# A change to a kernel

A Trainium2 kernel in raw Bass. Each change is traced through the code before it is run; then its result is given, and at the end why.

## The inputs

From the reference program:

~~~python
D_MODEL = 2048
BATCH = 1
SEQ = 256
DEPTH = 2
DEC_BATCH = 8
DEC_SEQ = 8
PAST_LEN = 2048
PAGE_SIZE = 128
N_EVEN = (DEPTH + 1) // 2
N_ODD = DEPTH // 2
ATTN_HEADS = 16
KV_HEADS = 4
HEAD_DIM = 64
GQA_GROUP = ATTN_HEADS // KV_HEADS
ATTN_WIDTH = ATTN_HEADS * HEAD_DIM
KV_WIDTH = KV_HEADS * HEAD_DIM
WINDOW = 128
HGRN_DK = 128
HGRN_DV = 128
HGRN_HEADS = (D_MODEL // 2) // HGRN_DK
HGRN_WIDTH = HGRN_HEADS * HGRN_DK
HGRN_VWIDTH = HGRN_HEADS * HGRN_DV
HGRN_CHUNK = 64
CONV_WIDTH = D_MODEL
CONV_K = 3
EVEN_IN = 2 * ATTN_WIDTH + 2 * KV_WIDTH + 2 * HGRN_WIDTH + 2 * HGRN_VWIDTH
EVEN_MIX = ATTN_WIDTH + HGRN_VWIDTH
ODD_IN = 4 * CONV_WIDTH
RMS_EPS = 1e-6
MASK_VALUE = -1e30
MIN_FORGET = 1e-20
kernel_name = 'hybrid_swa_hgrn2_shortconv_step'
_drawn_inputs = setup_inputs
def setup_inputs(seed: int = 0) -> dict:
    key = jax.random.key(seed)
    k = jax.random.split(key, 21)
    f32 = jnp.float32
    def nrm(kk, shape, scale):
        return jax.random.normal(kk, shape, f32) * scale
    return {
        'x_prompt': nrm(k[0], (BATCH, SEQ, D_MODEL), 1.0),
        'x_sample': nrm(k[1], (DEC_BATCH, DEC_SEQ, D_MODEL), 1.0),
        'cache_k': nrm(k[2], (N_EVEN, DEC_BATCH, WINDOW, KV_HEADS, HEAD_DIM), 1.0),
        'cache_v': nrm(k[3], (N_EVEN, DEC_BATCH, WINDOW, KV_HEADS, HEAD_DIM), 1.0),
        'state_hgrn': nrm(k[4], (N_EVEN, DEC_BATCH, HGRN_HEADS, HGRN_DK, HGRN_DV), 0.5),
        'state_conv': nrm(k[5], (N_ODD, DEC_BATCH, CONV_K - 1, CONV_WIDTH), 1.0),
        'c_prompt': nrm(k[6], (BATCH, D_MODEL), 1.0),
        'c_sample': nrm(k[7], (DEC_BATCH, D_MODEL), 1.0),
        'norm_w': 1.0 + nrm(k[8], (DEPTH, D_MODEL), 0.02),
        'ada_w': nrm(k[9], (DEPTH, D_MODEL, 3 * D_MODEL), 0.5 * D_MODEL ** -0.5),
        'ada_b': nrm(k[10], (DEPTH, 3 * D_MODEL), 0.02),
        'even_w_in': nrm(k[11], (N_EVEN, D_MODEL, EVEN_IN), D_MODEL ** -0.5),
        'even_w_out': nrm(k[12], (N_EVEN, EVEN_MIX, D_MODEL), EVEN_MIX ** -0.5),
        'q_norm_w': 1.0 + nrm(k[13], (N_EVEN, HEAD_DIM), 0.02),
        'k_norm_w': 1.0 + nrm(k[14], (N_EVEN, HEAD_DIM), 0.02),
        'attn_sinks': nrm(k[15], (N_EVEN, ATTN_HEADS), 0.5),
        'hgrn_lb_logits': nrm(k[16], (N_EVEN, HGRN_WIDTH), 0.5),
        'hgrn_norm_w': 1.0 + nrm(k[17], (N_EVEN, HGRN_DV), 0.02),
        'odd_w_in': nrm(k[18], (N_ODD, D_MODEL, ODD_IN), D_MODEL ** -0.5),
        'odd_conv_w': nrm(k[19], (N_ODD, CONV_K, CONV_WIDTH), CONV_K ** -0.5),
        'odd_w_out': nrm(k[20], (N_ODD, CONV_WIDTH, D_MODEL), CONV_WIDTH ** -0.5),
    }
def setup_inputs(seed=0):
    import zlib
    import numpy as np
    out = dict(_drawn_inputs(seed))
    spreads = {}
    factors = {'q_norm_w': 42.924, 'k_norm_w': 8.572, 'attn_sinks': 64.0, 'hgrn_norm_w': 24.144}
    for name, (base, spread) in spreads.items():
        noise = np.random.default_rng([zlib.crc32(name.encode()), seed]).standard_normal(out[name].shape)
        drawn = base * np.exp(spread * noise) if base else spread * noise
        out[name] = __import__('jax').numpy.asarray(drawn.astype(out[name].dtype))
    for name, factor in factors.items():
        out[name] = (out[name] * factor).astype(out[name].dtype)
    return out
~~~

## The kernel

This version passes the check below. Parts that the changes do not touch are left out, as marked.

~~~python
from contextlib import ExitStack
import concourse.bass as bass
from concourse import mybir
F32 = mybir.dt.float32
F32R = mybir.dt.float32r
ALU = mybir.AluOpType
ACT = mybir.ActivationFunctionType
AX = mybir.AxisListType
ds = bass.ds
P = 128
D = 2048
KC = D // P
SEQ, NB, NJ = 256, 8, 8
NS = NB * NJ
T = SEQ + NS
NSEQ = 1 + NB
UC = 256
QK = 4
HEADS, KVH, HD, WIN = 16, 4, 64, 128
HH, DK = 8, 128
# ... lines 21 to 24 left out
U_MID, U_ZA, U_ZB, U_OUT0, U_IN1, U_OUT1 = 8, 18, 22, 26, 34, 66
U_END = 74
C_Q, C_K, C_V, C_END = 0, 8, 10, 60
TQB, TS, TKB, TI = [18, 20, 28, 16], [12, 22, 30, 8], [14, 24, 32, 10], [16, 26, 34, 12]
# ... lines 29 to 31 left out
C_Y = 20
# ... lines 33 to 35 left out
NE = 4 * NA
BOFF = 2 * NA - NA // 2
ADA_COL = [g // 2 + 8 * (g % 2) for g in range(GA)]
ADA_AT = [0, 3, 6, 8, 10, 12, 14, 16, 16]
MID = [(U, q) for U in range(U_MID, U_OUT0) for q in range(4)] + [
    (U_OUT0 + u, q) for u, q in ((0, 0), (0, 1), (1, 0), (1, 1), (0, 2), (0, 3), (1, 2), (1, 3))]
N0, N1 = NE, NE + len(MID)
# ... lines 43 to 48 stand in the diff
    def __init__(self, eng, sem):
        self.eng, self.sem, self.n, self.reg, self.per = eng, sem, 0, None, 0
    def __call__(self, ins):
        ins.then_inc(self.sem, 1)
        self.n += 1
        return ins
    def settle(self):
        self.eng.wait_ge(self.sem, self.n if self.reg is None else self.reg * self.per + self.n)
    def enter(self, reg, per):
        self.reg, self.per, self.start = reg, per, self.n
    def leave(self, times):
        assert self.n - self.start == self.per, (self.n - self.start, self.per)
        self.n = self.start + self.per * times
        self.reg = None
def hybrid_step_kernel(nc, a, o):
    ctx = ExitStack()
    def sem(name):
        return ctx.enter_context(nc.semaphore(name))
    at = [16512]
    def sb(name, shape, dt=F32, where=None):
        size = 4
        for n in shape[1:]:
            size *= n
        size = (size + 31) // 32 * 32
        if where is None:
            where = at[0]
            at[0] += size
        return nc.alloc_sbuf_tensor_at(name, shape, dt, offset=where)
    raw = sb("raw", [P, 4, QK, UC])
    wh = sb("wh", [P, 4, QK, UC], F32R)
    o_wl = at[0]
    wl = sb("wl", [P, 4, QK, UC], F32R)
    adaw2 = sb("adaw2", [P, 4, QK, UC], F32, o_wl)
    o_adaw = at[0]
    adaw = sb("adaw", [P, 4, QK, UC])
    o_h = at[0]
    hh = sb("hh", [P, KC, T], F32R)
    hl = sb("hl", [P, KC, T], F32R)
    o_acts = at[0]
    acts = sb("acts", [P, C_END, T])
    yh = sb("yh", [P, KC, T], F32R, o_acts + C_Y * T * 4)
    yl = sb("yl", [P, KC, T], F32R, o_acts + (C_Y + KC) * T * 4)
    ident = sb("ident", [P, P])
    ones = sb("ones", [P, P])
    blk = sb("blk", [P, P])
    sel = sb("sel", [P, NSEQ])
    place = sb("place", [P, 32])
    seqm = sb("seqm", [NS, NB // 2])
    rmask = sb("rmask", [P, T])
    lmask = sb("lmask", [P, NL + 1, 64])
    pmask = sb("pmask", [P, 384])
# ... lines 100 to 105 stand in the diff
    s1 = sb("s1", [P, KC, NSEQ])
    adas = sb("adas", [P, UC])
    sct = sb("sct", [P, KC, 2 * NB])
    sinkp = sb("sinkp", [P, HEADS])
    sinks = sb("sinks", [P, 1])
    lb = sb("lb", [P, 4, HH])
    stmp = sb("stmp", [P, 2 * NS])
    o_work = at[0]
    norm = sb("norm", [P, 1280])
    soft = sb("soft", [P, 1280])
    assert at[0] <= nc.sbuf_usable_end, at[0]
# ... lines 117 to 124 left out
    def cols(c0, n, w, rows=P):
        return acts[0:rows, c0:c0 + (n * w + T - 1) // T, :].rearrange("p c t -> p (c t)")[:, 0:n * w].rearrange(
            "p (n w) -> p n w", n=n)
    xnat = cols(0, 3, D)
    cnat = cols(20, 1, D, NSEQ)
    scnat = cols(28, 1, D, 2 * NB)
# ... lines 131 to 134 left out
    def scratch(name, shape, off):
        return sb(name, shape, F32, o_h + 4 * off)
    def temp(name, shape, off):
        return sb(name, shape, F32, o_acts + C_TMP * T * 4 + off)
    def work(a, b):
        return sb(f"work{a}", [P, b - a], F32, o_work + 4 * a)
# ... lines 141 to 161 left out
    vz = sb("vz", [NS, NB // 2, P], F32, o_smask)
    osq = work(0, 320)
    om = work(1280, 1920)[:, :].rearrange("p (a t) -> p a t", a=2)
    orow = work(1920, 2560)
    xspill = nc.dram_tensor("xspill", [P, KC * T], F32, kind="Internal").ap()
    bank = [ctx.enter_context(nc.psum_tensor(f"bank{n}", [P, 512], F32)) for n in range(4)]
    pproj = ctx.enter_context(nc.psum_tensor("pproj", [P, 4, 512], F32))
# ... lines 169 to 174 stand in the diff
    h_sq, xc_new, lb_exp = sem("squared"), sem("x1_written"), sem("lb_exp")
    hp_out = sem("prompt_state_stored")
    bank_free = [sem("bank_free0"), sem("bank_free1")]
    h_hi, h_ready, hb_ready = sem("h_hi"), sem("h_ready"), sem("hb_ready")
    ada_used, ada_out, ada_sel, mod_done = (sem(x) for x in ("ada_used", "ada_out", "ada_sel", "mod_done"))
# ... lines 180 to 194 left out
        sem(x) for x in ("job_scores", "job_max", "job_exp", "job_probs", "job_pT", "job_pT_sb", "job_out", "job_gated"))
    g_f, g_ln, g_d, g_e, g_w, g_vt, g_vsb, g_kt, g_ksb = (
        sem(x) for x in ("hg_f", "hg_ln", "hg_diff", "hg_exp", "hg_weighted", "hg_vT", "hg_v", "hg_kT", "hg_k"))
    g_sc, g_st, g_u, g_s, g_o, g_osq, g_sum, g_ms, g_y, g_g, g_x = (
        sem(x) for x in ("hg_scores", "hg_masked", "hg_update", "hg_state", "hg_out", "hg_outsq", "hg_sum", "hg_mean",
                         "hg_rsqrt", "hg_gated", "hg_samples"))
# ... lines 201 to 212 left out
    w_in1, w_out1 = wview(a["odd_w_in"][0]), wview(a["odd_w_out"][0])
    w_ada = [wview(a["ada_w"][n]) for n in range(2)]
# ... lines 215 to 228 left out
    def loop(eng, n, body, *steps):
        if n == 1:
            body(0)
            return
        with eng.Fori(0, n) as i:
            for s, per in steps:
                s.enter(i, per)
            body(i)
        for s, _ in steps:
            s.leave(n)
# ... lines 239 to 248 left out
    def hgrn_store(pool, h):
        pool.wait_ge(g_s, 4 * h + 4)
        pool.dma_start(o["sh_p"][0, 0, h], sst[:, 3]).then_inc(hp_out, 16)
# ... lines 252 to 255 left out
    def _(sp):
        sp.dma_start(cnat[0:1, 0, :], a["c_prompt"]).then_inc(s_cin, 16)
        sp.dma_start(cnat[1:NSEQ, 0, :], a["c_sample"]).then_inc(s_cin, 16)
        sp.dma_start(vnat1[:, 0, :], a["ada_b"].rearrange("l (c p) -> (l c) p", p=P)).then_inc(s_vec, 16)
        sp.dma_start(vnat2[0:32, 0, :], a["norm_w"].rearrange("l (c p) -> (l c) p", p=P)).then_inc(s_vec, 16)
        sp.dma_start(vnat2[32:80, 0, :], a["odd_conv_w"].rearrange("l i (c p) -> (l i c) p", p=P)).then_inc(s_vec, 16)
        sp.dma_start(vnat2[80:88, 0, :], a["hgrn_lb_logits"].rearrange("l (c p) -> (l c) p", p=P)).then_inc(s_vec, 16)
        for n, name in ((0, "q_norm_w"), (1, "k_norm_w")):
            for half in range(2):
                sp.dma_start(vnat2[88 + n:89 + n, 0, 64 * half:64 * half + 64], a[name]).then_inc(s_vec, 16)
        sp.dma_start(vnat2[90:91, 0, :], a["hgrn_norm_w"]).then_inc(s_vec, 16)
        sp.dma_start(scnat[:, 0, :], a["state_conv"].rearrange("l b r d -> (l b r) d")).then_inc(s_scin, 16)
        def load_ada(G, col, layer):
            for s in range(4):
                sp.wait_ge(ada_used, 4 * G - 3 + s)
                sp.dma_start(adaw[:, s], w_ada[layer][:, QK * s:QK * s + QK, ds(col, UC)]).then_inc(s_aq[s], 16)
        def load_ada_chunk(cc):
            G, s = divmod(cc, 4)
            if G in (2, 3, 4):
                sp.wait_ge(ada_used, 4 * (G - 2) + s + 1)
            elif G > 4:
                sp.wait_ge(ada_used, 4 * (G - 1) + s + 1)
            buf, landed = (adaw2, s_aq2) if G in (1, 3) else (adaw, s_aq)
            sp.dma_start(buf[:, s], w_ada[0][:, QK * s:QK * s + QK, ds(ADA_COL[G] * UC, UC)]).then_inc(landed[s], 16)
        def load_early(n):
            u, kq = n % NA, n // NA
            if n >= 4:
                sp.wait_ge(lo_ready, n - 3)
            sp.dma_start(raw[:, n % 4], w_in0[:, QK * kq:QK * kq + QK, ds(early[u][1], UC)]).then_inc(s_wq[n % 4], 16)
        def load_unit(U, w, col, wait=True):
            for q in range(4):
                if wait:
                    sp.wait_ge(lo_ready, 4 * U + q - 3)
                sp.dma_start(raw[:, q], w[:, QK * q:QK * q + QK, ds(col, UC)]).then_inc(s_wq[q], 16)
        for t in range(2):
            sp.dma_start(xnat[:, t, :], a["x_prompt"][0, t * P:(t + 1) * P, :]).then_inc(s_xin, 16)
        sp.dma_start(xnat[0:NS, 2, :], a["x_sample"].rearrange("b j d -> (b j) d")).then_inc(s_xin, 16)
# ... lines 293 to 302 left out
        for n in range(N0, N0 + 3):
            U, q = MID[n - N0]
            sp.wait_ge(lo_ready, n - 3)
            name, m = UNITS[U - U_MID]
            sp.dma_start(raw[:, n % 4], w_in0[:, QK * q:QK * q + QK, ds(mid_cols[name] + m * UC, UC)])\
                .then_inc(s_wq[n % 4], 16)
        for n in range(N0 + 3, N1):
# ... lines 310 to 315 stand in the diff
                src = w_in0[:, QK * q:QK * q + QK, ds(mid_cols[name] + m * UC, UC)]
            else:
                src = w_out0[:, QK * q:QK * q + QK, ds((U - U_OUT0) * UC, UC)]
            sp.dma_start(raw[:, n % 4], src).then_inc(s_wq[n % 4], 16)
        def out0(i):
            for p in range(2):
# ... lines 322 to 337 stand in the diff
        loop(sp, 4, out1)
    @block.gpsimd
    def _(pool):
        g = nc.gpsimd
# ... lines 342 to 350 left out
        st(g.memset(cond[:], 0.0))
        st(g.memset(sel[:], 0.0))
        for j in range(4):
            select(sel[:], [[-1, NSEQ]], -32 * j, 1, ALU.not_equal, 1.0)
# ... lines 355 to 376 left out
        for l, h in enumerate(LEVELS):
# ... lines 378 to 398 left out
        pool.wait_ge(h_ready, KC)
# ... lines 400 to 435 left out
        pool.wait_ge(h_ready, KC + HH)
# ... lines 437 to 439 left out
        def conv_state_out(i):
            pool.wait_ge(e_cso, i + 1)
            pool.dma_start(o["sc_p"][0, 0][:, ds(i * UC, UC)], csn[0:2]).then_inc(stored, 16)
            pool.dma_start(o["sc_s"][0].rearrange("b r d -> (b r) d")[:, ds(i * UC, UC)], csn[32:48]).then_inc(stored, 16)
        loop(pool, 8, conv_state_out)
        for u in range(8):
            pool.wait_ge(f_e, u + 1)
            c = slice(u * UC, u * UC + UC)
# ... lines 448 to 452 left out
        pool.wait_ge(hs_out, 16 * HH)
        pool.wait_ge(hp_out, 16 * HH)
        pool.wait_ge(kv_out, 16 * 18)
        pool.wait_ge(passthru, 32)
# ... lines 457 to 471 stand in the diff
                        mm(out, wh[:, q, k, cs], opl[:, kk, :], start=False, stop=False)
                        last = mm(out, wl[:, q, k, cs], oph[:, kk, :], start=False, stop=(kk == KC - 1))
                last.then_inc(quarter_used, 1)
        def mid_quarter(n):
            U, q = MID[n - N0]
            if q == 0:
                pe.wait_ge(bank_free[U % 2], BOFF + U // 2)
            pe.wait_ge(lo_ready, n + 1)
            if U >= U_OUT0:
                pe.wait_ge(h_ready, KC + QK * q + QK)
            for m in range(2):
                out = pproj[:, 2 * (U % 2) + m, 0:T]
                cs = slice(m * P, m * P + P)
                for k in range(QK):
                    kk = QK * q + k
                    mm(out, wh[:, n % 4, k, cs], hh[:, kk, :], start=(kk == 0), stop=False)
# ... lines 488 to 497 stand in the diff
                last.then_inc(ada_used, 1)
        def ada_chunk(cc):
            G, s = divmod(cc, 4)
            if G and s == 0:
                pe.wait_ge(ada_out, G)
            buf = adaw2 if G in (1, 3) else adaw
            pe.wait_ge(s_aq2[s] if G in (1, 3) else s_aq[s], 16 * (1 + G // 2) if G < 4 else 16 * (G - 1))
            for j in range(4):
                last = mm(bank[0][32 * j:32 * j + 32, 0:UC], cond[:, QK * s + j, :], buf[:, s, j, :],
                          start=(s == 0), stop=(s == 3), skip_group_check=True)
            last.then_inc(ada_used, 1)
        def ada_first(G):
            for s in range(4):
                ada_chunk(4 * G + s)
        def early_quarter(n):
# ... lines 513 to 515 left out
            pe.wait_ge(lo_ready, n + 1)
            for m in range(2):
                out = pproj[:, 2 * (n % 2) + m, 0:T]
                cs = slice(m * P, m * P + P)
                for k in range(QK):
                    kk = QK * kq + k
                    if m == 0 and k % 2 == 0:
                        pe.wait_ge(h_ready, kk + 2)
                    mm(out, wh[:, n % 4, k, cs], hh[:, kk, :], start=(k == 0), stop=False)
# ... lines 525 to 536 stand in the diff
        pe.wait_ge(s_cin, 32)
        for c in range(KC):
            last = tr(bank[0][:, NSEQ * c:NSEQ * c + NSEQ], cnat[0:NSEQ, 0, c * P:c * P + P], ident[0:NSEQ, 0:NSEQ])
        last.then_inc(s_tp, 1)
        pe.wait_ge(s_vec, 16 * 9)
# ... lines 542 to 561 left out
        ada_select(0, first=True)
        ada_first(1)
        def norm_sum(layer):
# ... lines 565 to 569 left out
            mm(bank[2][:, 0:T], ones[:], ssq, start=True, stop=True).then_inc(ss_sum, 1)
        pe.wait_ge(consts, 2)
        pe.wait_ge(xc_act, KC)
        mm(bank[3][:, 0:WIN], rep8[:], m8[:, 0, 0:WIN], start=True, stop=True).then_inc(s_tp, 1)
        pe.wait_ge(s_tpe, 4)
        mm(bank[3][:, 0:512], rep8[:], m8[:, 0, WIN:WIN + 512], start=True, stop=True).then_inc(s_tp, 1)
# ... lines 576 to 588 left out
        def kv_rows(t):
            if t == 0:
                pe.wait_ge(mod_done, GA)
# ... lines 592 to 610 left out
        def scores(j):
# ... lines 612 to 617 left out
            if j < 4:
                for e in range(2):
                    b = 2 * j + e
                    for kv in range(KVH):
                        kc, rows = kv // 2, slice(64 * (kv % 2), 64 * (kv % 2) + 64)
# ... lines 623 to 626 left out
            else:
# ... lines 628 to 630 left out
                kv, rows = hd // 4, slice(64 * (hd % 2), 64 * (hd % 2) + 64)
# ... lines 632 to 651 left out
        def outputs(j):
# ... lines 653 to 658 left out
            if j >= 4:
                hd = j - 4
                rows, vs = slice(64 * (hd % 2), 64 * (hd % 2) + 64), slice(64 * (hd // 4), 64 * (hd // 4) + 64)
# ... lines 662 to 685 left out
        def hgrn_scores(h):
# ... lines 687 to 693 left out
            kk, qq = head_tile(TKB, h), head_tile(TQB, h)
# ... lines 695 to 703 left out
        def square_sum(h):
            pe.wait_ge(g_osq, h + 1)
            pe.wait_ge(g_x, h + 1)
            mm(bank[3][:, 0:T], ones[:], osq[:], start=True, stop=True).then_inc(g_sum, 1)
# ... lines 708 to 717 left out
        def prompt_updates(h):
            pe.wait_ge(g_m, h + 1)
            pe.wait_ge(g_ksb, h + 1)
            for half in range(2):
                rows = slice(64 * half, 64 * half + 64)
# ... lines 723 to 727 left out
        def sample_scores(h):
            pe.wait_ge(g_m, h + 1)
            WS = hbuf[:, NL * SEQ:NL * SEQ + 3 * NS].rearrange("p (l t) -> p l t", l=3)
            kk, qq = head_tile(TKB, h), head_tile(TQB, h)
            for l in range(3):
                mm(bank[1][0:64, 64 * l:64 * l + 64], WS[:, l, :], WS[:, l, :], start=True, stop=True)
            mm(bank[1][0:64, 192:256], kk[:, SEQ:T], qq[:, SEQ:T], start=True, stop=True).then_inc(g_sc2, 1)
# ... lines 735 to 743 left out
        def sample_updates(h):
# ... lines 745 to 748 left out
            mm(bank[1][:, :], ken[32:64, 2, :], vz[32:64, :, :], start=True, stop=True).then_inc(g_u, 1)
        def head_outputs(h):
# ... lines 751 to 753 left out
            for c in range(4):
                rows, t = slice(64 * (c % 2), 64 * (c % 2) + 64), c // 2
# ... lines 756 to 759 left out
                mm(out, vn[rows, t, :], s_t[rows, t, :], start=(c == 0), stop=True).then_inc(g_o, 1)
            pe.wait_ge(g_o, 6 * h + 4)
            mm(bank[2][:, SEQ:T], vn[0:NS, 2, :], s_t[0:NS, 2, :], start=True, stop=False).then_inc(g_o, 1)
# ... lines 763 to 766 left out
        def spread_root(h):
# ... lines 768 to 770 left out
            if h >= 3:
                pe.wait_ge(g_y, h - 2)
# ... lines 773 to 808 left out
        for n in range(NE):
# ... lines 810 to 814 left out
            if n < NE - NA:
                for g in ada_done(n % NA):
                    ada_select(4 * (n // NA + 1) + g)
            side(n)
        for n in range(N0, N1):
            U, q = MID[n - N0]
# ... lines 821 to 850 stand in the diff
                pe.wait_ge(f_e, u)
            for m in range(2):
                for t in range(3):
                    r = P if t < 2 else NS
                    last = tr(bank[t][0:r, m * P:m * P + P], xo[par][:, m, t * P:t * P + r], ident[:])
            last.then_inc(f_t, 1)
        def out1(i):
            first = isinstance(i, int) and i == 0
            for p in range(2):
                unit((i + U_OUT1 // 2, i * 2 + U_OUT1 + p), p, yh, yl, 3 * KC)
                if not (first and p == 0):
                    y_rows(2 * i + p - 1, 1 - p)
        out1(0)
        with pe.Fori(1, 3) as i:
# ... lines 865 to 868 left out
    def _(act):
        A = nc.scalar.activation
        st = Steps(act, act_s)
        def split_hi(U, q):
            act.wait_ge(s_wq[q], 16 * U + 16)
# ... lines 874 to 880 stand in the diff
            if evac:
# ... lines 882 to 888 stand in the diff
            if n >= 4:
                act.wait_ge(quarter_used, n - 3)
            A(wh[:, n % 4], raw[:, n % 4], ACT.Copy).then_inc(hi_ready, 1)
        def first_partial(n):
            act.wait_ge(quarter_used, n + 1)
# ... lines 894 to 904 stand in the diff
        A(vecs[:, 0:187], bank[1][:, 0:187], ACT.Copy).then_inc(vecs_done, 1)
        act.wait_ge(s_tp, 3)
        A(sct[:], bank[2][:, 0:256].rearrange("p (c r) -> p c r", c=KC), ACT.Copy).then_inc(s_tpe, 3)
        for c in range(KC):
# ... lines 909 to 913 left out
            A(acts[:, C_X0 + c, :], ps, ACT.Copy).then_inc(xc_act, 1)
            if c == KC // 2 - 1:
                ada_evac(0, True)
        ada_evac(1)
        act.wait_ge(s_tp, 4 + KC)
        A(smask[:, 0:WIN], bank[3][:, 0:WIN], ACT.Copy).then_inc(s_tpe, 1)
        act.wait_ge(s_tp, 5 + KC)
        A(smask[:, WIN:WIN + 512], bank[3][:, 0:512], ACT.Copy).then_inc(s_tpe, 1)
# ... lines 922 to 928 left out
        def modulate(layer, j, par):
            n = KC // 2 * layer + j + 1
            h = hbs[par]
            act.wait_ge(h_nrm, n)
            for e in range(2):
                sh = mods[:, ds(48 * layer + 2 * j + e, 1), 0:1].rearrange("p c s -> p (c s)")
                s1c = s1[:, ds(2 * j + e, 1), 0:1].rearrange("p c s -> p (c s)")
# ... lines 936 to 939 left out
            A(hh[:, ds(2 * j, 2), :], h, ACT.Copy).then_inc(h_hi, 1)
        def head_squares(x, s):
            if not (isinstance(s, int) and s == 0):
# ... lines 943 to 948 left out
        def rows_out(t):
# ... lines 950 to 953 left out
            A(vnat[0:r, t, :], ps[0:r, 256:512], ACT.Copy).then_inc(t_sb, 1)
# ... lines 955 to 965 left out
        def scaled(j):
            act.wait_ge(j_rs, j + 1)
            c, pj, nm = edge(j), p4[:, j % 4, :], stmp[:, 8 * (j % 4):8 * (j % 4) + 8]
            A(pj[:, c:PW], pj[:, c:PW], ACT.Copy, scale=nm[:, 5:6]).then_inc(j_p, 1)
        def probs_out(j):
# ... lines 971 to 974 left out
            if j >= 4:
                A(pt[:, 0:384], ps[:, 0:384], ACT.Copy).then_inc(j_ptsb, 1)
            else:
                A(pt[:, 0:256], ps[:, 0:256], ACT.Copy)
                A(pt[0:NS, 256:512], ps[0:NS, 256:512], ACT.Copy).then_inc(j_ptsb, 1)
        def prompt_out(j):
            act.wait_ge(j_o, j + 1)
            hd = j - 4
            rows = slice(64 * (hd % 2), 64 * (hd % 2) + 64)
            A(acts[rows, C_Q + hd // 2, 0:SEQ], bank[3][rows, 0:SEQ], ACT.Copy).then_inc(j_g, 1)
# ... lines 985 to 1000 left out
        def evacuate(U):
# ... lines 1002 to 1004 left out
            if name == "qb":
                if n == 3:
                    act.wait_ge(g_vt, 2)
                A(pair_tiles(TQB, n), ps, ACT.Copy, scale=float(DK) ** -0.5).then_inc(bank_free[U % 2], 1)
            elif name == "i":
# ... lines 1010 to 1012 left out
                A(pair_tiles(TI, n), ps, ACT.Copy).then_inc(bank_free[U % 2], 1)
# ... lines 1014 to 1031 left out
        def rows_of_v(h):
# ... lines 1033 to 1039 left out
            A(vn[0:NS, 2, :], bank[1][0:NS, 256:384], ACT.Copy).then_inc(g_vsb, 1)
        def rows_of_k(h):
# ... lines 1042 to 1045 left out
            A(ken[0:NS, 2, :], bank[3][0:NS, 256:384], ACT.Copy).then_inc(g_ksb, 1)
        def sample_rows(h):
# ... lines 1048 to 1050 left out
            A(onat[:], bank[3][:, 0:256].rearrange("p (e v) -> p e v", e=2), ACT.Copy).then_inc(g_onsb, 1)
# ... lines 1052 to 1061 left out
        def head_mean(h):
            act.wait_ge(g_sum, h + 1)
            g = slice(32 * (h % 4), 32 * (h % 4) + 32)
            A(om[g, h // 4, :], bank[3][g, 0:T], ACT.Copy).then_inc(g_ms, 1)
# ... lines 1066 to 1107 left out
        def x1_squares(u):
            act.wait_ge(xc_new, u + 1)
            A(hb, acts[:, ds(C_X1 + 2 * u, 2), :], ACT.Square).then_inc(h_sq, 1)
# ... lines 1111 to 1114 left out
        ada_evac(2)
        modulate(0, 0, 0)
        ada_evac(3)
# ... lines 1118 to 1120 left out
        for n in range(NE):
# ... lines 1122 to 1124 left out
            if n < NE - NA:
                for g in ada_done(jn):
                    ada_evac(4 * sg + g)
# ... lines 1128 to 1131 left out
        for n in range(N0, N1):
            split_early(n + 3)
            if n == N0 + 1:
                forget_gates(0)
            U = (n - N0) // 4 + U_MID - 1
            if n % 4 == 0 and U_MID <= U < U_OUT0:
# ... lines 1138 to 1143 stand in the diff
                    act.wait_ge(z_done, k + 1)
                    act.wait_ge(quarter_used, n)
                    A(hh[:, 2 * k:2 * k + 2, :], acts[:, 2 * k:2 * k + 2, :], ACT.Copy).then_inc(h_hi, 1)
            if n == 101:
                act.wait_ge(g_rt, 1)
                rsqrt(orow[:], om.rearrange("p a t -> p (a t)")).then_inc(g_rt, 1)
            if n in (104, 105, 106):
                for h in range(3 * (n - 104), min(HH, 3 * (n - 103))):
                    act.wait_ge(g_y, h + 1)
                    act.wait_ge(quarter_used, 103 + h // 4)
                    A(hh[:, HH + h, :], head_tile(TQB, h), ACT.Copy).then_inc(h_hi, 1)
            if n == N1 - 1:
                x1_squares(0)
        split_early(N1 + 3)
# ... lines 1158 to 1172 stand in the diff
                def evac():
                    if k == 0:
                        act.wait_ge(bank_free[1], BOFF + U_IN1 // 2 + 2 * i - 1)
                        A(u_sb, ps, ACT.Copy).then_inc(bank_free[0], 1)
                    elif k == 3:
                        act.wait_ge(h_ready, 3 * KC + 2 * i)
                        A(sz, ps, ACT.Sigmoid).then_inc(e_z, 1)
                around(U, evac)
                if k == 3:
                    for m in range(2):
                        act.wait_ge(e_y, 2 * i + m + 1)
                        A(yh[:, ds(2 * i + m, 1), :], gc[:, m:m + 1, :], ACT.Copy).then_inc(e_yh, 1)
            act.wait_ge(e_cst, i + 1)
# ... lines 1186 to 1192 stand in the diff
                r = P if t < 2 else NS
                last = A(ynat[0:r, t, ds(u * UC, UC)], bank[t][0:r, 0:UC], ACT.Copy)
            last.then_inc(f_e, 1)
        def out1(i):
            first, last = (isinstance(i, int) and i == n for n in (0, 3))
            for p in range(2):
                more = not (last and p == 1)
                for q in range(3 if more else 0):
                    split_hi(U_OUT1 + 2 * i + p + 1, q)
                if not (first and p == 0):
                    y_rows(2 * i + p - 1)
                if more:
                    split_hi(U_OUT1 + 2 * i + p + 1, 3)
        out1(0)
        with act.Fori(1, 3) as i:
# ... lines 1208 to 1211 left out
    def _(dve):
        V = nc.vector
        st = Steps(dve, dve_s)
        tt, tsc, stt = V.tensor_tensor, V.tensor_scalar, V.scalar_tensor_tensor
# ... lines 1216 to 1222 stand in the diff
            if evac:
                dve.wait_ge(quarter_used, 4 * U + 4)
# ... lines 1225 to 1231 stand in the diff
            if n < 4:
                dve.wait_ge(ada_used, 16)
            tt(wl[:, n % 4], raw[:, n % 4], wh[:, n % 4].bitcast(F32), ALU.subtract).then_inc(lo_ready, 1)
        def add_partial(n):
# ... lines 1236 to 1243 left out
        def mod_first(G):
            dve.wait_ge(ada_sel, G + 1)
            c = 2 * ADA_COL[G]
            tt(mods[:, c:c + 2, :], bank[1][:, 0:2 * NSEQ].rearrange("p (m s) -> p m s", m=2),
               adab[:, c:c + 2][:, :, None].to_broadcast([P, 2, NSEQ]), ALU.add).then_inc(mod_done, 1)
        def mod_out(G, ps=bank[1]):
            dve.wait_ge(ada_sel, G + 1)
            tt(mods[:, ds(2 * G, 2), :], ps[:, 0:2 * NSEQ].rearrange("p (m s) -> p m s", m=2),
               adab[:, ds(2 * G, 2)][:, :, None].to_broadcast([P, 2, NSEQ]), ALU.add).then_inc(mod_done, 1)
# ... lines 1253 to 1256 left out
        tt(cond[:, :, 0:NSEQ], bank[0][:, 0:KC * NSEQ].rearrange("p (c s) -> p c s", c=KC),
           soft[:, 0:KC * NSEQ].rearrange("p (c s) -> p c s", c=KC), ALU.mult).then_inc(cond_done, 1)
# ... lines 1259 to 1272 left out
        def token_norm(layer):
            dve.wait_ge(ss_sum, layer + 1)
            tsc(hb[:, 0, :], bank[2][:, 0:T], 1.0 / D, EPS, ALU.mult, ALU.add).then_inc(ms_ready, 1)
# ... lines 1276 to 1278 left out
        def scales(layer, j, n):
            return st(stt(s1[:, ds(j, n), :], mods[:, ds(48 * layer + 16 + j, n), :], 1.0,
                          nw[:, ds(16 * layer + j, n)][:, :, None].to_broadcast([P, n, NSEQ]), ALU.add, ALU.mult))
        def modulate(layer, j, par, cx):
            n = KC // 2 * layer + j + 1
            h = hbs[par]
            tt(h, acts[:, ds(cx + 2 * j, 2), :], rstd[:, None, :].to_broadcast([P, 2, T]), ALU.mult).then_inc(h_nrm, 1)
# ... lines 1286 to 1292 left out
        def low_part(layer, j, par):
            dve.wait_ge(h_hi, (KC // 2 + 4 + HH) * layer + j + 1)
            tt(hl[:, ds(2 * j, 2), :], hbs[par], hh[:, ds(2 * j, 2), :].bitcast(F32), ALU.subtract).then_inc(h_ready, 2)
# ... lines 1296 to 1305 left out
        def first_pair(j):
            dve.wait_ge(mod_done, 2 * j + 2)
# ... lines 1308 to 1439 left out
        def weighted(h, lv, n):
            base, width, levels = SPANS[n]
            t = slice(0, SEQ) if n == 0 else slice(SEQ, T)
            kk, qq = head_tile(TKB, h), head_tile(TQB, h)
# ... lines 1444 to 1485 left out
        def states(h):
            b = head_tile(TS, h)
            dve.wait_ge(g_u, 3 * h + 2)
            if h >= 1:
                dve.wait_ge(hp_out, 16 * h)
# ... lines 1491 to 1508 left out
        def norm_out(h):
            dve.wait_ge(g_xb, h + 1)
            z = head_tile(TQB, h)
            stt(z, bank[1 + h % 3][:, 0:T], hn, z, ALU.mult, ALU.mult).then_inc(g_y, 1)
        def mix_low(c, n, src, hi):
            dve.wait_ge(h_hi, hi)
            tt(hl[:, c:c + n, :], src, hh[:, c:c + n, :].bitcast(F32), ALU.subtract).then_inc(h_ready, n)
# ... lines 1516 to 1571 left out
        def residual(i, p, gate, out_sem, out):
# ... lines 1573 to 1582 left out
            tt(out[:, :, SEQ:T], acts[:, ds(C_X1 + 4 * i + 2 * p, 2), SEQ:T], gtmp, ALU.add).then_inc(out_sem, 1)
        def residual0(u):
# ... lines 1585 to 1588 left out
            dve.wait_ge(quarter_used, 4 * U_OUT0 + 6 + 2 * u)
# ... lines 1590 to 1611 left out
        for n in range(N0, N1):
            if n == N0:
                add_partial(NE - 1)
            side(n)
            split_early(n + 3)
            U = (n - N0) // 4 + U_MID - 1
            if n % 4 == 0 and U_ZA <= U < U_OUT0:
# ... lines 1619 to 1624 stand in the diff
            if n == 110:
                residual0(0)
            if n == 111:
                add_squares(0)
        split_early(N1 + 3)
        residual0(1)
        add_squares(1)
        def out0(i):
            for p in range(2):
# ... lines 1634 to 1647 stand in the diff
                dve.wait_ge(h_ready, 2 * KC + 2 * j - 2)
# ... lines 1649 to 1657 stand in the diff
                def evac():
                    if k == 0:
                        for m in range(2):
                            V.tensor_copy(cin[:, m, 258:338].rearrange("p (b c) -> p b c", c=10)[:, :, 0:2],
                                          sct[:, ds(2 * i + m, 1), :].rearrange("p c (b r) -> p (c b) r", r=2))
                    elif k == 1:
                        dve.wait_ge(bank_free[0], 2 * i + BOFF + U_IN1 // 2 + 1)
# ... lines 1665 to 1669 left out
                        dve.wait_ge(bank_free[1], 2 * i + BOFF + U_IN1 // 2 + 1)
# ... lines 1671 to 1675 left out
                        for tap in range(3):
                            for m in range(2):
                                w = cw[:, tap, ds(2 * i + m, 1)]
# ... lines 1679 to 1684 left out
                    elif k == 2:
# ... lines 1686 to 1690 left out
                        dve.wait_ge(bank_free[0], 2 * i + BOFF + U_IN1 // 2 + 2)
                    else:
                        dve.wait_ge(e_z, i + 1)
                        tt(sz, sz, ps, ALU.mult).then_inc(bank_free[1], 1)
                        dve.wait_ge(bank_free[1], 2 * i + BOFF + U_IN1 // 2 + 2)
                        for m in range(2):
                            tt(gc[:, m, :], gc[:, m, :], sz[:, m, :], ALU.mult).then_inc(e_y, 1)
                around(U, evac)
                if k == 3:
                    for m in range(2):
# ... lines 1701 to 1708 stand in the diff
        loop(dve, 3, out1, (st, 4))
        around(U_END - 2, lambda: residual(3, 0, 80, f_x, xo[0]))
        around(U_END - 1, lambda: residual(3, 1, 80, f_x, xo[1]), True)
    ctx.close()
_INS = ["x_prompt", "x_sample", "cache_k", "cache_v", "state_hgrn", "state_conv", "c_prompt", "c_sample", "norm_w",
        "ada_w", "ada_b", "even_w_in", "even_w_out", "q_norm_w", "k_norm_w", "attn_sinks", "hgrn_lb_logits",
        "hgrn_norm_w", "odd_w_in", "odd_conv_w", "odd_w_out"]
_OUTS = [("y_p", (1, SEQ, D)), ("y_s", (NB, NJ, D)), ("ck_p", (1, 1, WIN, KVH, HD)), ("cv_p", (1, 1, WIN, KVH, HD)),
         ("sh_p", (1, 1, HH, DK, DK)), ("sc_p", (1, 1, 2, D)), ("ck_s", (1, NB, WIN, KVH, HD)),
         ("cv_s", (1, NB, WIN, KVH, HD)), ("sh_s", (1, NB, HH, DK, DK)), ("sc_s", (1, NB, 2, D))]
# ... lines 1719 to 1733 left out
~~~

## The check

Each version is built for the chip and then run in the instruction-level simulator with its race detector on. The run must end, and the outputs must be finite and agree with the reference within bounds. A version can fail by a data race, a semaphore race, a deadlock, NaN or inf, wrong values, a read of memory that it has not written, or a refusal by the build. The simulator fills memory that was never written with NaN and refuses most reads of bytes that still belong to an earlier tile. The race detector takes semaphore waits and drains, with what follows from them, as order. Queue order serves between TensorE's matmuls and transposes, except in the row-tile case below; on another engine it does not order a compute instruction's write after an earlier compute instruction's read, whatever the distance. It also counts as data races, when nothing orders them, two engines on one PSUM bank and 32-partition quadrant, reads included; two matmuls from different row tiles of one tiling mode into one bank and quadrant; and two Pool instructions in which different Q7 cores both read or both write the same 16 partitions, the cores being counted from each operand's start partition. A wait on an engine's compute instruction covers its earlier compute instructions. Most reads of SBUF or PSUM bytes last written under another tensor's name are refused, padding included.

## Change 1, to the kernel above

~~~diff
--- before.py
+++ after.py
@@ -43,6 +43,8 @@
 UNITS = [("i", 0)] + [(x, n) for n in (1, 2, 3) for x in ("qb", "f", "i")] + [("za", n) for n in range(4)] + [
     ("zb", n) for n in range(4)]
 J0, H0 = 36, 59
+ADA1_AT = N0 + MID.index((U_OUT0 + 1, 0))
+GAP = (40, 41, 42)
 LN_AT, SCAN_AT = [35, 46, 58, 70], [37, 47, 59, 71]
 NJOB = NB // 2 + HEADS
 class Steps:
@@ -100,6 +102,8 @@
     o_smask = at[0]
     smask = sb("smask", [P, WIN + NB * NS])
     rep8 = sb("rep8", [NJ, P])
+    adaw_gap = [sb(f"adaw_gap{n}", [P, 4, QK, UC], F32, o_acts + (C_Y * T + n * 4 * QK * UC) * 4) for n in range(2)]
+    adas_gap = [sb(f"adas_gap{n}", [P, UC], F32, o_acts + (16 * T + 704 + n * UC) * 4) for n in range(2)]
     cond = sb("cond", [P, KC, 32])
     mods = sb("mods", [P, 96, NSEQ])
     vecs = sb("vecs", [P, 96 + 92])
@@ -169,6 +173,7 @@
     s_wq = [sem(f"w_landed{n}") for n in range(4)]
     s_aq = [sem(f"ada_landed{n}") for n in range(4)]
     s_aq2 = [sem(f"ada2_landed{n}") for n in range(4)]
+    s_ag = [sem(f"ada_gap_landed{n}") for n in range(2)]
     h_nrm, h_aff = sem("h_normed"), sem("h_affine")
     s_cst, s_vec, s_xin, s_cin, s_scin = (sem(x) for x in ("const_landed", "vec_landed", "x_landed", "c_landed", "sc_landed"))
     hi_ready, lo_ready, quarter_used = (sem(x) for x in ("hi_ready", "lo_ready", "quarter_used"))
@@ -310,6 +315,8 @@
             U, q = MID[n - N0]
             if q == 3 and U < U_OUT0:
                 load_ada(U + 8, (U + 8) % 24 * UC, (U + 8) // 24)
+            if n == ADA1_AT + 1:
+                load_ada(34, 10 * UC, 1)
             sp.wait_ge(lo_ready, n - 3)
             if U < U_OUT0:
                 name, m = UNITS[U - U_MID]
@@ -322,16 +329,33 @@
                 U = U_OUT0 + 2 * i + p
                 for q in range(4):
                     if q == 3:
-                        load_ada(32 + 2 * i + p, (8 + 2 * i + p) * UC, 1)
+                        if isinstance(i, int) and p == 1:
+                            load_ada(40, 16 * UC, 1)
+                        else:
+                            load_ada(33 + 2 * i + p, (9 + 2 * i + p) * UC, 1)
                     sp.wait_ge(lo_ready, 4 * U + q - 3)
                     sp.dma_start(raw[:, q], w_out0[:, QK * q:QK * q + QK, ds((2 * i + p) * UC, UC)]).then_inc(s_wq[q], 16)
-        with sp.Fori(1, 4) as i:
+        with sp.Fori(1, 3) as i:
             out0(i)
-        def in1(i):
-            load_ada(40 + i, (16 + i) * UC, 1)
-            for k, part in enumerate((0, 1, 2, 3)):
-                load_unit(U_IN1 + 4 * i + k, w_in1, part * D + i * UC)
-        loop(sp, 8, in1)
+        sp.wait_ge(h_ready, 2 * KC)
+        sp.wait_ge(hp_out, 16 * HH)
+        for n in range(2):
+            for s in range(4):
+                sp.dma_start(adaw_gap[n][:, s], w_ada[1][:, QK * s:QK * s + QK, (17 + n) * UC:(18 + n) * UC])\
+                    .then_inc(s_ag[n], 16)
+        out0(3)
+        def in1(i, ada):
+            for k in range(4):
+                U = U_IN1 + 4 * i + k
+                for q in range(4):
+                    if ada and k == 3 and q == 3:
+                        load_ada(43 + i, (19 + i) * UC, 1)
+                    sp.wait_ge(lo_ready, 4 * U + q - 3)
+                    sp.dma_start(raw[:, q], w_in1[:, QK * q:QK * q + QK, ds(k * D + i * UC, UC)]).then_inc(s_wq[q], 16)
+        with sp.Fori(0, 5) as i:
+            in1(i, True)
+        with sp.Fori(5, 8) as i:
+            in1(i, False)
         def out1(i):
             for p in range(2):
                 load_unit(U_OUT1 + 2 * i + p, w_out1, (2 * i + p) * UC)
@@ -457,15 +481,25 @@
     @block.tensor
     def _(pe):
         mm, tr = nc.tensor.matmul, nc.tensor.transpose
-        def unit(U, par, oph, opl, need):
+        def ada_accumulate_gap(n):
+            pe.wait_ge(s_ag[n], 64)
+            for s in range(4):
+                for j in range(4):
+                    last = mm(bank[1 + 2 * n][32 * j:32 * j + 32, 0:UC], cond[:, QK * s + j, :], adaw_gap[n][:, s, j, :],
+                              start=(s == 0), stop=(s == 3), skip_group_check=True)
+                last.then_inc(ada_used, 1)
+        def unit(U, par, oph, opl, need, pairs=False):
             b0 = 2 * par
             pe.wait_ge(bank_free[par], U[0] + BOFF)
             for q in range(4):
                 pe.wait_ge(lo_ready, 4 * U[1] + q + 1)
-                pe.wait_ge(h_ready, need + QK * q + QK)
+                if not pairs:
+                    pe.wait_ge(h_ready, need + QK * q + QK)
                 for m in range(2):
                     for k in range(QK):
                         kk = QK * q + k
+                        if pairs and m == 0 and k % 2 == 0:
+                            pe.wait_ge(h_ready, need + kk + 2)
                         out = pproj[:, b0 + m, 0:T]
                         cs = slice(m * P, m * P + P)
                         mm(out, wh[:, q, k, cs], oph[:, kk, :], start=(kk == 0), stop=False)
@@ -488,10 +522,10 @@
                     mm(out, wh[:, n % 4, k, cs], hl[:, kk, :], start=False, stop=False)
                     last = mm(out, wl[:, n % 4, k, cs], hh[:, kk, :], start=False, stop=(kk == KC - 1))
             last.then_inc(quarter_used, 1)
-        def ada_accumulate(G):
+        def ada_accumulate(G, landed=None):
             pe.wait_ge(ada_out, G)
             for s in range(4):
-                pe.wait_ge(s_aq[s], 16 * (G - 1))
+                pe.wait_ge(s_aq[s], 16 * (G - 1) if landed is None else 16 * landed)
                 for j in range(4):
                     last = mm(bank[0][32 * j:32 * j + 32, 0:UC], cond[:, QK * s + j, :], adaw[:, s, j, :],
                               start=(s == 0), stop=(s == 3), skip_group_check=True)
@@ -525,12 +559,12 @@
                     mm(out, wh[:, n % 4, k, cs], hl[:, kk, :], start=False, stop=False)
                     last = mm(out, wl[:, n % 4, k, cs], hh[:, kk, :], start=False, stop=(k == QK - 1))
             last.then_inc(quarter_used, 1)
-        def ada_select(G, ps=bank[1], first=False):
+        def ada_select(G, ps=bank[1], first=False, rows=adas):
             pe.wait_ge(ada_out, G + 1)
             if not first:
                 pe.wait_ge(mod_done, G)
             for m in range(2):
-                last = mm(ps[:, NSEQ * m:NSEQ * m + NSEQ], adas[:, m * P:m * P + P], sel[:],
+                last = mm(ps[:, NSEQ * m:NSEQ * m + NSEQ], rows[:, m * P:m * P + P], sel[:],
                           start=True, stop=True)
             last.then_inc(ada_sel, 1)
         pe.wait_ge(consts, 1)
@@ -821,30 +855,52 @@
             if U < U_OUT0 and q == 0:
                 pe.wait_ge(mod_done, U + 8)
                 ada_accumulate(U + 8)
+            if n == ADA1_AT:
+                pe.wait_ge(mod_done, 34)
+                ada_accumulate(34)
             mid_quarter(n)
             if U < U_OUT0 and q == 1:
                 ada_select(U + 8, bank[0][:, UC:UC + 2 * NSEQ])
+            if n == ADA1_AT + 1:
+                ada_select(34)
             side(n)
         def out0(i):
             for p in range(2):
-                ada_accumulate(32 + 2 * i + p)
+                ada = not (isinstance(i, int) and p == 1)
+                if ada:
+                    ada_accumulate(33 + 2 * i + p)
                 unit((i + U_OUT0 // 2, i * 2 + U_OUT0 + p), p, hh, hl, KC)
-                ada_select(32 + 2 * i + p)
-        with pe.Fori(1, 4) as i:
+                if ada:
+                    ada_select(33 + 2 * i + p)
+        with pe.Fori(1, 3) as i:
             out0(i)
+        out0(3)
+        ada_accumulate(40)
         norm_sum(1)
-        def in1(i):
-            ada_accumulate(40 + i)
+        pe.wait_ge(mod_done, 40)
+        for n in range(2):
+            ada_accumulate_gap(n)
+        def in1(i, ada):
+            first = isinstance(i, int)
+            if ada and not first:
+                ada_accumulate(42 + i, i + 40)
             for k in range(4):
                 U = U_IN1 + 4 * i + k
-                unit((i * 2 + (U_IN1 + k) // 2, U), k % 2, hh, hl, 2 * KC)
-            ada_select(40 + i)
+                unit((i * 2 + (U_IN1 + k) // 2, U), k % 2, hh, hl, 2 * KC, first and k == 0)
+                if first and k < 3:
+                    ada_select(GAP[k], rows=([adas] + adas_gap)[k])
+            if ada and not first:
+                ada_select(42 + i)
             pe.wait_ge(e_cs, 2 * i + 2)
             for m in range(2):
                 tr(bank[2][0:2, m * P:m * P + P], cst[:, m, 0:2], ident[:])
                 last = tr(bank[3][0:16, m * P:m * P + P], cst[:, m, 2:18], ident[:])
             last.then_inc(e_cst, 1)
-        loop(pe, 8, in1)
+        in1(0, True)
+        with pe.Fori(1, 6) as i:
+            in1(i, True)
+        with pe.Fori(6, 8) as i:
+            in1(i, False)
         def y_rows(u, par):
             pe.wait_ge(f_x, u + 1)
             if not (isinstance(u, int) and u == 0):
@@ -874,7 +930,7 @@
             if not isinstance(U, int) or U > 0:
                 act.wait_ge(quarter_used, 4 * U + q - 3)
             A(wh[:, q], raw[:, q], ACT.Copy).then_inc(hi_ready, 1)
-        def around(U, evac, last=False):
+        def around(U, evac, last=False, hold=False):
             if not last:
                 for q in range(3):
                     split_hi(U + 1, q)
@@ -882,7 +938,7 @@
                 act.wait_ge(quarter_used, 4 * U + 4)
                 act.wait_ge(hi_ready, 4 * U + 7)
                 evac()
-            if not last:
+            if not last and not hold:
                 split_hi(U + 1, 3)
         def split_early(n):
             act.wait_ge(s_wq[n % 4], 16 * (n // 4) + 16)
@@ -894,11 +950,11 @@
             c, _, scale = early[n]
             A(acts[:, c:c + 2, :], pproj[:, 2 * (n % 2):2 * (n % 2) + 2, 0:T], ACT.Copy, scale=scale)\
                 .then_inc(bank_free[n % 2], 1)
-        def ada_evac(G, first=False):
+        def ada_evac(G, first=False, out=adas, ps=bank[0]):
             act.wait_ge(ada_used, 4 * G + 4)
-            if not first:
+            if not first and out is adas:
                 act.wait_ge(ada_sel, G)
-            A(adas[:], bank[0][:, 0:UC], ACT.Copy).then_inc(ada_out, 1)
+            A(out[:], ps[:, 0:UC], ACT.Copy).then_inc(ada_out, 1)
         act.wait_ge(s_tp, 1)
         A(soft[:, 0:KC * NSEQ], bank[0][:, 0:KC * NSEQ], ACT.Sigmoid).then_inc(csig, 1)
         act.wait_ge(s_tp, 2)
@@ -1138,6 +1194,8 @@
                 evacuate(U)
             if n % 4 == 0 and U + 1 < U_OUT0:
                 ada_evac(U + 9)
+            if n == ADA1_AT:
+                ada_evac(34)
             side(n)
             if n in (101, 102):
                 for k in (0, 1) if n == 101 else (2, 3):
@@ -1158,15 +1216,24 @@
         x1_squares(1)
         def out0(i):
             for p in range(2):
-                ada_evac(32 + 2 * i + p)
-                around(U_OUT0 + 2 * i + p, lambda: x1_squares(2 * i + p))
-        with act.Fori(1, 4) as i:
+                last = isinstance(i, int) and p == 1
+                if not last:
+                    ada_evac(33 + 2 * i + p)
+                around(U_OUT0 + 2 * i + p, lambda: x1_squares(2 * i + p), hold=last)
+        with act.Fori(1, 3) as i:
             out0(i)
+        out0(3)
         token_rsqrt(1)
         for j in range(KC // 2):
             modulate(1, j, j % 2)
-        def in1(i):
-            ada_evac(40 + i)
+            if j == 1:
+                split_hi(U_IN1, 3)
+            if 1 <= j < 4:
+                ada_evac(GAP[j - 1], out=([adas] + adas_gap)[j - 1], ps=bank[(0, 1, 3)[j - 1]])
+        def in1(i, ada):
+            first = isinstance(i, int)
+            if ada and not first:
+                ada_evac(42 + i)
             for k in range(4):
                 U = U_IN1 + 4 * i + k
                 ps = pproj[:, 2 * (k % 2):2 * (k % 2) + 2, 0:T]
@@ -1186,7 +1253,11 @@
             act.wait_ge(stored, 32 * i + 16)
             A(csn[0:2], bank[2][0:2, 0:UC], ACT.Copy)
             A(csn[32:48], bank[3][0:16, 0:UC], ACT.Copy).then_inc(e_cso, 1)
-        loop(act, 8, in1)
+        in1(0, True)
+        with act.Fori(1, 6) as i:
+            in1(i, True)
+        with act.Fori(6, 8) as i:
+            in1(i, False)
         def y_rows(u):
             act.wait_ge(f_t, u + 1)
             for t in range(3):
@@ -1216,7 +1287,7 @@
         def split_lo(U, q):
             dve.wait_ge(hi_ready, 4 * U + q + 1)
             tt(wl[:, q], raw[:, q], wh[:, q].bitcast(F32), ALU.subtract).then_inc(lo_ready, 1)
-        def around(U, evac, last=False):
+        def around(U, evac, last=False, hold=False):
             if not last:
                 for q in range(3):
                     split_lo(U + 1, q)
@@ -1225,7 +1296,7 @@
                 if not last:
                     dve.wait_ge(lo_ready, 4 * U + 7)
                 evac()
-            if not last:
+            if not last and not hold:
                 split_lo(U + 1, 3)
         def split_early(n):
             dve.wait_ge(hi_ready, n + 1)
@@ -1619,6 +1690,8 @@
                 gate_z(U - U_ZA)
             if n % 4 == 2 and U + 1 < U_OUT0:
                 mod_out(U + 9, bank[0][:, UC:UC + 2 * NSEQ])
+            if n == ADA1_AT + 2:
+                mod_out(34)
             if n in (101, 102):
                 for k in (0, 1) if n == 101 else (2, 3):
                     mix_low(2 * k, 2, pair_tiles([0, 2, 4, 6], k), KC // 2 + k + 1)
@@ -1634,14 +1707,18 @@
                 def evac():
                     residual(i, p, 32, xc_new, acts[:, ds(C_X1 + 4 * i + 2 * p, 2), :])
                     add_squares(2 * i + p)
-                around(U_OUT0 + 2 * i + p, evac)
-                mod_out(32 + 2 * i + p)
-        with dve.Fori(1, 4) as i:
+                last = isinstance(i, int) and p == 1
+                if last:
+                    dve.wait_ge(mod_done, 40)
+                    scales(1, 0, KC)
+                around(U_OUT0 + 2 * i + p, evac, hold=last)
+                if not last:
+                    mod_out(33 + 2 * i + p)
+        with dve.Fori(1, 3) as i:
             st.enter(i - 1, 4)
             out0(i)
-        st.leave(3)
-        dve.wait_ge(mod_done, 40)
-        scales(1, 0, KC)
+        st.leave(2)
+        out0(3)
         token_norm(1)
         for j in range(KC // 2):
             if j >= 2:
@@ -1649,9 +1726,12 @@
             modulate(1, j, j % 2, C_X1)
             if j >= 1:
                 low_part(1, j - 1, (j - 1) % 2)
+            if j == 2:
+                split_lo(U_IN1, 3)
         low_part(1, KC // 2 - 1, 1)
         st(V.memset(cin[:, :, 0:2], 0.0))
-        def in1(i):
+        def in1(i, ada):
+            first = isinstance(i, int)
             for k in range(4):
                 U = U_IN1 + 4 * i + k
                 ps = pproj[:, 2 * (k % 2):2 * (k % 2) + 2, 0:T]
@@ -1701,8 +1781,21 @@
                         dve.wait_ge(e_yh, 2 * i + m + 1)
                         tt(yl[:, ds(2 * i + m, 1), :], gc[:, m:m + 1, :], yh[:, ds(2 * i + m, 1), :].bitcast(F32),
                            ALU.subtract).then_inc(h_ready, 1)
-            mod_out(40 + i)
-        loop(dve, 8, in1, (st, 6))
+                if first and k < 3:
+                    mod_out(GAP[k])
+            if ada and not first:
+                mod_out(42 + i)
+        st.n0 = st.n
+        in1(0, True)
+        assert st.n - st.n0 == 6
+        with dve.Fori(1, 6) as i:
+            st.enter(i - 1, 6)
+            in1(i, True)
+        st.leave(5)
+        with dve.Fori(6, 8) as i:
+            st.enter(i - 6, 6)
+            in1(i, False)
+        st.leave(2)
         def out1(i):
             for p in range(2):
                 around(U_OUT1 + 2 * i + p, lambda: residual(i, p, 80, f_x, xo[p]))
~~~

### Trace

**Step 1. The hunks in order.**
- Constants: `ADA1_AT` and `GAP = (40, 41, 42)`.
- SBUF: `adaw_gap[0..1]` and `adas_gap[0..1]`, aliased into `acts`. New semaphores `s_ag[0..1]`.
- SP: group 34 loads in the mid phase. `out0` runs for i = 1, 2 and then 3, with groups shifted by one. Groups 41 and 42 go to `adaw_gap`. `in1` splits into trips 0–4 with an ada load and 5–7 without.
- PE: `ada_accumulate_gap` (banks 1 and 3), `pairs` in `unit`, `landed` in `ada_accumulate`, `rows` in `ada_select`. Group 34 runs at `ADA1_AT`, `out0` is peeled, group 40 and the gap groups come before `in1`, and `in1` becomes 0, 1–5, 6–7.
- ACT: `hold`, `ada_evac(out, ps)`, group 34 at `ADA1_AT`, three evacuations between `modulate` calls, `in1` split.
- DVE: `hold`, `mod_out(34)`, `scales` moved up, `split_lo(U_IN1, 3)` moved, `mod_out(GAP[k])`, `in1` split with `Steps` bookkeeping.

**Step 2. Numbering.** `load_unit` ties `lo_ready` to 4U+q, and `U_MID = 8`, so N0 = 32 and NA = 8. MID has 18·4 + 8 = 80 entries, so N1 = 112. The pair (27, 0) is entry 74, so `ADA1_AT` = 106.

Mid units U = 8..25 carry groups 16..33. Then come 34 at n = 106; 33+2i+p = 35, 36, 37, 38 for i = 1, 2; 39 in `out0(3)`; 40; gap groups 41, 42; and 42+i = 43..47 for i = 1..5. Every group up to 47 appears once on PE. SP loads the same ones: 34, 35–38, 39, 40, the gap pair, and 43+i for i = 0..4. The columns agree: (19+i) is 43−24 at i = 0, and 17+n is 41−24 at n = 0.

**Step 3. Does group 34 at n = 106 work?** SP issues `load_ada(34, …)` before raw quarter 107, waiting for `ada_used` 133..136, which group 33 supplies. Raw 106 is already issued by then, so nothing circles. PE waits for `mod_done` 34, ACT evacuates at its n = 106 step after `split_early(109)`, which needs `quarter_used` 106 (quarter 105 done). PE selects after quarter 107 and DVE adds at 108. This chain moves.

**Step 4. `out0(3)` and `hold`.** For p = 1, PE, ACT and DVE all skip the group, while SP loads group 40 with waits 157+s, met by group 39 (160). ACT and DVE both leave out quarter 3 of unit 34 and both do it later: ACT after `modulate(1, 1)`, needing `quarter_used` 136, which unit 33 gives; DVE at j = 2, needing `hi_ready` 140. The DVE `dve.wait_ge(mod_done, 40)` follows its own `mod_out(39)` from p = 0. No cycle is found here.

**Step 5. Gap buffers.** `adaw_gap` covers bytes 25600 to 58368 of `acts`, columns 20 to 45.6. `adas_gap` covers 23296 to 25344, below column 20. SP waits for `h_ready` 32 and `hp_out` 128 before writing. The offset `C_X1` and the last readers of some of those columns are in lines left out, so that overlap cannot be settled on the page. PE reads each gap tile after `pe.wait_ge(s_ag[n], 64)`, all four DMAs' full count, which is the value that means landed data.

**Step 6. Bank 1 between gap and select.** Group 41 accumulates in bank 1, and ACT reads it in `ada_evac(41, …)` at j = 2. `ada_select(40)` also writes bank 1 but waits only for `ada_out` 41. Could it meet ACT's read? It follows unit 34, whose last pair needs `h_ready` 48. That comes from `low_part(1, 7, 1)`, which waits for ACT's `h_hi` of j = 7, behind the evacuations at j = 2 and 3. The order holds, for bank 3 too.

The handshake continues: `ada_select(41)` needs `mod_done` 41, given by `mod_out(40)` at k = 0; `ada_select(42)` needs 42, given at k = 1. `mod_done` is 43 after trip 0.

**Step 7. `ada_used` across the gap.** Groups 0..42 each add 4, so the count is 172 on entry to `in1`. `load_ada(43)` waits for 169+s, at most 172. SP's trip 0 therefore issues it.

**Step 8. The landed count for group 43.** PE now calls `ada_accumulate(42 + i, i + 40)`, so the wait is `s_aq[s]` ≥ 16·(i+40). At i = 1 that is 16·41 = 656. How many loads raise `s_aq[s]`?

By `load_ada_chunk`, groups 1 and 3 go to `s_aq2`. Groups 0 and 2 are two loads, and 4..40 are 37 more: 39 in all, matching the unchanged rule 16·(G−1) at G = 40. Groups 41 and 42 raise `s_ag`, not `s_aq`. Group 43 is therefore load 40, bringing `s_aq[s]` to 640.

An unseen extra load is unlikely: it would have let the old waits of 16·(G−1) pass one load early. The old last wait, G = 47, asked for 46, exactly 2 + 44.

**Step 9. Can the missing 16 arrive from load 44?** SP issues `load_ada(43 + i, …)` for group 44 in its trip i = 1, behind `sp.wait_ge(ada_used, 4 * G - 3 + s)`, 173 for s = 0. The count stands at 172, and the 173rd increment is group 43's first quarter on PE. PE is the waiter: it stands at `s_aq[0]` ≥ 656 with 640 present. SP waits for PE and PE waits for SP.

The last trip confirms it. At i = 5 the wait is for 45 loads, while only 39 + 5 = 44 are ever issued. No schedule meets it.

**Step 10. Remaining places.** DVE's `Steps`: trip 0 adds 6, then `enter(i - 1, 6)` with `leave(5)`, then `enter(i - 6, 6)` with `leave(2)`: 8·6 steps in all. For `out0`, `enter(i - 1, 4)` with `leave(2)` is followed by direct steps. The `in1` loops have equal ranges on PE, ACT and DVE, and SP's 0–4 and 5–7 cover eight trips. `unit` still waits on `bank_free` by its index.

**Step 11. Weighing.** The one open item is the overlap of `adaw_gap` with columns whose last use is not printed; it is only a possibility. The off-by-one in `i + 40` stops PE at the top of trip 1 of `in1` on every schedule, with the load of group 44 never issued. ACT then waits for `ada_used` 176 and DVE for ACT's `hi_ready` 157. The forecast is a hang there.

Verdict before the run: it deadlocks (chance of passing: 3 in 100).

### Result

The version failed with a data race.

~~~text
PsumBankConflict: PSUM bank conflict (core 0): PE WRITE(bank1) and the earlier DVE READ(bank1) both use PSUM bank 1, partitions 0-31, and nothing orders them: the earlier instruction is DVE instruction #943 and engine PE is only synchronized with DVE instructions through #938.
Prior Instruction I-12936 : DVE TensorScalarPtr wait:S[hg_root_spread]>=7 out=[dt.float32@acts_56_set+5120:[[19200, 128], [1, 320]]] in=[dt.float32@bank1_set:[[512, 128], [1, 320]], dt.float32@vecs_76_set+186:[[188, 128], [1, 1]], dt.float32@acts_56_set+5120:[[19200, 128], [1, 320]]] op0=AluOpType.mult reverse0=False op1=AluOpType.mult reverse1=False apply_transpose=False is_tensor_scalar_addr=False is_scalar_tensor_tensor=True is_tensor_tensor_scan=False negate_second_output=False  update:S[hg_rsqrt]++1
Current Instruction I-6482 :  PE Matmult wait:S[mod_done]>=34 out=[dt.float32@bank1_set:[[512, 128], [1, 9]]] in=[dt.float32@sel_62_set:[[9, 128], [1, 9]], dt.float32@adas_78_set:[[256, 128], [1, 128]]] start_tensor_calc=True stop_tensor_calc=True tile_size=(128, 128) tile_position=(0, 0) 
~~~

## Trying a fix

The message sets PE's `ada_select(34)`, 9 columns of bank 1, against a DVE read of bank 1 waiting for `hg_root_spread` 7. That is `norm_out(6)`: it reads `bank[1 + h % 3]` and raises `g_y` (`hg_rsqrt`) to 7. PE waits for `mod_done` 34 and `ada_out` 35. Before `ada_evac(34)` ACT has waited only for `g_y` 6, in its n = 105 step; 7 and 8 come after it. The change moved a bank 1 select to n = 107, among the head outputs. PE needs `g_y` 7. Head 7 uses bank 2, so 8 is unnecessary. A wait leaves the bank choice and `mod_out(34)` alone. Separately, steps 8 and 9 found a real hang that this race came before: `s_aq[s]` gets 39 loads through group 40, so group 43 is load 40, `i + 39`.

~~~diff
--- before.py
+++ after.py
@@ -863,4 +863,5 @@
                 ada_select(U + 8, bank[0][:, UC:UC + 2 * NSEQ])
             if n == ADA1_AT + 1:
+                pe.wait_ge(g_y, 7)
                 ada_select(34)
             side(n)
@@ -884,5 +885,5 @@
             first = isinstance(i, int)
             if ada and not first:
-                ada_accumulate(42 + i, i + 40)
+                ada_accumulate(42 + i, i + 39)
             for k in range(4):
                 U = U_IN1 + 4 * i + k
~~~

`norm_out(6)` ran before the select in the failing run, so its own producers do not need that select and the wait should not close a cycle. It puts the bank 1 read before PE's write. With `i + 39` the last trip asks for 44 loads, exactly those issued, and group 44's load no longer faces a stopped PE. The main risk is a hidden overlap of `adaw_gap` or `adas_gap` with readers in left-out lines. A pass is likelier than not. Chance of passing: 77 in 100.

The patched version passed the check.

The run confirms that with the two edits together neither the race nor a hang is met; neither edit was run alone, so the hang rests on the count, and nothing was run on a chip. The wait is on the very read that collides, so it cures the fault. It gives up the overlap of the group 34 select with head 6's read and keeps the change whole. Passing `bank[0][:, UC:UC + 2 * NSEQ]` to both `ada_select(34)` and `mod_out(34)` is another place to mend, not run. It would need one more order: `ada_accumulate(35)` writes bank 0 and itself waits only for `ada_out` 35 and the landed loads, so `mod_out(34)`'s read would have to be shown to come first, or a wait for `mod_done` 35 added.

## Why change 1 failed

The rule comes from the check's bank rule and from the PSUM page of the Trainium skill: a TensorE write and a VectorE read in one bank and quadrant at the same time collide, raise an error and can give wrong data. Before the change, group 34 was selected in `out0(1)`, after quarter 109 had waited for `h_ready` 32, which the mixed columns of every head supply. Quarter 107 needs only 24.

A chip would be harmed whenever the two overlap; a select landing before the read would also replace the first 18 columns that `norm_out(6)` reads from bank 1.

For the second fault the rule is that a landed count has to cover the loads issued on that semaphore up to that group, and must not ask for a load that is never issued or is issued only after the waiting step; loads sent to `s_ag` do not raise `s_aq`.

The trace in hindsight. Step 3 is where the race was missed. It followed `ada_used`, `mod_done` and raw quarters for group 34 and concluded "This chain moves", which holds as to progress, but it never asked which bank `ada_select(34)` writes or who else uses it. The printed `ps=bank[1]` default, `stt(z, bank[1 + h % 3][:, 0:T], hn, z, ...)` and ACT's `g_y` loop placed after `ada_evac(34)` point to that read as unordered; lines left out could have held another wait, and the message shows that none covers it. Step 6 tested bank 1 only inside the gap groups, and there it said `ada_select(40)` waits "only" for `ada_out` 41, though that select also waits for `mod_done` 40.

Steps 8 and 9 recount correctly. That hang is a real second fault, which the first run did not reach because the race at n = 107 is met earlier. The patched version has `i + 39`, which asks for 640 at i = 1 and 704 at i = 5. Step 11 therefore ranked a later fault first, and its claim that the `adaw_gap` overlap was "the one open item" was false, since the bank 1 accesses around n = 107 had not been checked.

To carry over. When a PSUM-writing helper is called at a new point in a schedule, resolve its default bank and list every engine's accesses to that bank around that point. Then check which exact head or step each wait really covers.
